# Keep-warm matmuls around the router's rank step, with reordered vector-engine work in the post-FFN norm and the first expert

A Trainium2 kernel in raw Bass, reviewed for correctness before it was run.

## The reference

~~~python
import math
import jax, jax.numpy as jnp
from jax import lax
import numpy as np
D_MODEL = 1024
BATCH = 1
SEQ = 256
DEPTH = 2
GRID_W = 64
CTX_LEN = 256
MIX_WIDTH = D_MODEL
DA_WIDTH = MIX_WIDTH // 2
DA_HEADS = 4
DA_VDIM = DA_WIDTH // DA_HEADS
DA_HEAD_DIM = DA_VDIM // 2
SG_WIDTH = MIX_WIDTH - DA_WIDTH
SG_GROUPS = 4
SG_GROUP_DIM = SG_WIDTH // SG_GROUPS
CHUNK = 128
Q_BLOCK = 128
ROPE_BASE = 10000.0
D_FF = 2816
N_EXPERTS = 8
TOP_K = 2
D_EXPERT = 3584
N_DENSE = (DEPTH + 1) // 2
N_MOE = DEPTH // 2
EPS = 1e-6
IN_COLS = 3 * DA_WIDTH + 2 * SG_WIDTH
kernel_name = "hybrid_diffattn_sgu_moe_dit"
def rmsnorm(x, g):
    xf = x.astype(jnp.float32)
    y = xf * lax.rsqrt(jnp.mean(xf * xf, axis=-1, keepdims=True) + EPS)
    return (y * g.astype(jnp.float32)).astype(x.dtype)
def layernorm(x, g, b):
    xf = x.astype(jnp.float32)
    mu = jnp.mean(xf, axis=-1, keepdims=True)
    var = jnp.mean(jnp.square(xf - mu), axis=-1, keepdims=True)
    y = (xf - mu) * lax.rsqrt(var + EPS)
    return (y * g.astype(jnp.float32) + b.astype(jnp.float32)).astype(x.dtype)
def modulate(h, shift, scale):
    return h * (1 + scale) + shift
def axial_rope_tables(n_tokens, dtype):
    rows = n_tokens // GRID_W
    row = jnp.repeat(jnp.arange(rows, dtype=jnp.float32), GRID_W)
    col = jnp.tile(jnp.arange(GRID_W, dtype=jnp.float32), rows)
    half = DA_HEAD_DIM // 2
    inv = ROPE_BASE ** (-jnp.arange(0, half, 2, dtype=jnp.float32) / half)
    ang_r = row[:, None] * inv
    ang_c = col[:, None] * inv
    ang = jnp.concatenate([ang_r, ang_r, ang_c, ang_c], axis=-1)
    return jnp.cos(ang).astype(dtype), jnp.sin(ang).astype(dtype)
def apply_rope(x, cos, sin):
    xs = x.reshape(x.shape[:-1] + (2, 2, DA_HEAD_DIM // 4))
    rot = jnp.concatenate([-xs[..., 1:2, :], xs[..., 0:1, :]], axis=-2).reshape(x.shape)
    return x * cos[:, None, None, :] + rot * sin[:, None, None, :]
def diff_attention(q, k, v, lam):
    b, sq = q.shape[0], q.shape[1]
    nb = sq // Q_BLOCK
    qb = q.reshape(b, nb, Q_BLOCK, DA_HEADS, 2, DA_HEAD_DIM).transpose(1, 0, 2, 3, 4, 5)
    scale = DA_HEAD_DIM ** -0.5
    def block(qi):
        s = jnp.einsum('bqhmd,bkhmd->bhmqk', qi, k).astype(jnp.float32) * scale
        p = jax.nn.softmax(s, axis=-1)
        w = p[:, :, 0] - lam.astype(jnp.float32) * p[:, :, 1]
        return jnp.einsum('bhqk,bkhe->bqhe', w.astype(v.dtype), v)
    out = lax.map(block, qb)
    return out.transpose(1, 0, 2, 3, 4).reshape(b, sq, DA_HEADS, DA_VDIM)
def diff_head_out(o, subln_g, lambda_init):
    o = rmsnorm(o, subln_g) * (1.0 - lambda_init)
    return o.reshape(o.shape[0], o.shape[1], DA_WIDTH)
def spatial_gating(u, gv, ln_g, ln_b, w_s, b_s):
    b, s, _ = u.shape
    vn = layernorm(gv, ln_g, ln_b)
    vc = vn.reshape(b, s // CHUNK, CHUNK, SG_GROUPS, SG_GROUP_DIM)
    mixed = jnp.einsum('gpq,bcqge->bcpge', w_s, vc) + b_s.T[None, None, :, :, None]
    return u * mixed.reshape(b, s, SG_WIDTH)
def swiglu(h, w1, w3, w2):
    return (jax.nn.silu(h @ w1) * (h @ w3)) @ w2
def moe_swiglu(h, router_w, w1, w3, w2):
    shp = h.shape
    t = h.reshape(-1, shp[-1])
    logits = (t @ router_w).astype(jnp.float32)
    top_v, top_i = lax.top_k(logits, TOP_K)
    top_w = jax.nn.softmax(top_v, axis=-1)
    gates = jnp.sum(jax.nn.one_hot(top_i, N_EXPERTS, dtype=jnp.float32) * top_w[..., None], axis=1)
    gates = gates.astype(h.dtype)
    y = jnp.zeros_like(t)
    for e in range(N_EXPERTS):
        y = y + gates[:, e:e + 1] * swiglu(t, w1[e], w3[e], w2[e])
    return y.reshape(shp)
def split_heads_qkv(p):
    q, k, v = p[..., :DA_WIDTH], p[..., DA_WIDTH:2 * DA_WIDTH], p[..., 2 * DA_WIDTH:3 * DA_WIDTH]
    b, s = p.shape[0], p.shape[1]
    q = q.reshape(b, s, DA_HEADS, 2, DA_HEAD_DIM)
    k = k.reshape(b, s, DA_HEADS, 2, DA_HEAD_DIM)
    v = v.reshape(b, s, DA_HEADS, DA_VDIM)
    return q, k, v
def setup_inputs(seed: int = 0) -> dict:
    key = jax.random.key(seed)
    ks = jax.random.split(key, 28)
    f32 = jnp.float32
    nrm = lambda k, shape, s: (jax.random.normal(k, shape, f32) * s)
    gain = lambda k, shape: 1.0 + 0.05 * jax.random.normal(k, shape, f32)
    D = D_MODEL
    return {
        "x": nrm(ks[0], (BATCH, SEQ, D), 1.0),
        "c": nrm(ks[1], (BATCH, D), 1.0),
        "ctx": nrm(ks[2], (BATCH, CTX_LEN, D), 1.0),
        "c_ctx": nrm(ks[3], (D,), 1.0),
        "ada_w": nrm(ks[4], (DEPTH, D, 6 * D), 0.5 * D ** -0.5),
        "ada_b": nrm(ks[5], (DEPTH, 6 * D), 0.02),
        "pre_mix_g": gain(ks[6], (DEPTH, D)),
        "post_mix_g": gain(ks[7], (DEPTH, D)),
        "pre_ffn_g": gain(ks[8], (DEPTH, D)),
        "post_ffn_g": gain(ks[9], (DEPTH, D)),
        "w_in": nrm(ks[10], (DEPTH, D, IN_COLS), D ** -0.5),
        "w_out": nrm(ks[11], (DEPTH, MIX_WIDTH, D), MIX_WIDTH ** -0.5),
        "lam_q1": nrm(ks[12], (DEPTH, DA_HEAD_DIM), 0.1),
        "lam_k1": nrm(ks[13], (DEPTH, DA_HEAD_DIM), 0.1),
        "lam_q2": nrm(ks[14], (DEPTH, DA_HEAD_DIM), 0.1),
        "lam_k2": nrm(ks[15], (DEPTH, DA_HEAD_DIM), 0.1),
        "subln_g": gain(ks[16], (DEPTH, DA_VDIM)),
        "sg_ln_g": gain(ks[17], (DEPTH, SG_WIDTH)),
        "sg_ln_b": nrm(ks[18], (DEPTH, SG_WIDTH), 0.02),
        "sg_w": nrm(ks[19], (DEPTH, SG_GROUPS, CHUNK, CHUNK), CHUNK ** -0.5),
        "sg_b": 1.0 + nrm(ks[20], (DEPTH, SG_GROUPS, CHUNK), 0.02),
        "ffn_w1": nrm(ks[21], (N_DENSE, D, D_FF), D ** -0.5),
        "ffn_w3": nrm(ks[22], (N_DENSE, D, D_FF), D ** -0.5),
        "ffn_w2": nrm(ks[23], (N_DENSE, D_FF, D), D_FF ** -0.5),
        "router_w": nrm(ks[24], (N_MOE, D, N_EXPERTS), D ** -0.5),
        "moe_w1": nrm(ks[25], (N_MOE, N_EXPERTS, D, D_EXPERT), D ** -0.5),
        "moe_w3": nrm(ks[26], (N_MOE, N_EXPERTS, D, D_EXPERT), D ** -0.5),
        "moe_w2": nrm(ks[27], (N_MOE, N_EXPERTS, D_EXPERT, D), D_EXPERT ** -0.5),
    }
def reference(x, c, ctx, c_ctx, ada_w, ada_b, pre_mix_g, post_mix_g, pre_ffn_g, post_ffn_g,
              w_in, w_out, lam_q1, lam_k1, lam_q2, lam_k2, subln_g, sg_ln_g, sg_ln_b, sg_w, sg_b,
              ffn_w1, ffn_w3, ffn_w2, router_w, moe_w1, moe_w3, moe_w2):
    n_lat = x.shape[1]
    cos, sin = axial_rope_tables(n_lat, x.dtype)
    x_lat, x_ctx = x, ctx
    for l in range(DEPTH):
        last = l == DEPTH - 1
        lambda_init = 0.8 - 0.6 * math.exp(-0.3 * l)
        ms = jnp.split(jax.nn.silu(c) @ ada_w[l] + ada_b[l], 6, axis=-1)
        ms = [m[:, None, :] for m in ms]
        mc = jnp.split(jax.nn.silu(c_ctx) @ ada_w[l] + ada_b[l], 6, axis=-1)
        lam = (jnp.exp(jnp.sum(lam_q1[l] * lam_k1[l])) - jnp.exp(jnp.sum(lam_q2[l] * lam_k2[l]))
               + lambda_init)
        h_lat = modulate(rmsnorm(x_lat, pre_mix_g[l]), ms[0], ms[1])
        h_ctx = modulate(rmsnorm(x_ctx, pre_mix_g[l]), mc[0], mc[1])
        p_lat = h_lat @ w_in[l]
        q_l, k_l, v_l = split_heads_qkv(p_lat)
        q_l = apply_rope(q_l, cos, sin)
        k_l = apply_rope(k_l, cos, sin)
        u_l = p_lat[..., 3 * DA_WIDTH:3 * DA_WIDTH + SG_WIDTH]
        g_l = p_lat[..., 3 * DA_WIDTH + SG_WIDTH:]
        if last:
            p_kv = h_ctx @ w_in[l][:, DA_WIDTH:3 * DA_WIDTH]
            bc, sc = p_kv.shape[0], p_kv.shape[1]
            k_c = p_kv[..., :DA_WIDTH].reshape(bc, sc, DA_HEADS, 2, DA_HEAD_DIM)
            v_c = p_kv[..., DA_WIDTH:].reshape(bc, sc, DA_HEADS, DA_VDIM)
        else:
            p_ctx = h_ctx @ w_in[l]
            q_c, k_c, v_c = split_heads_qkv(p_ctx)
        k_all = jnp.concatenate([k_c, k_l], axis=1)
        v_all = jnp.concatenate([v_c, v_l], axis=1)
        a_lat = diff_head_out(diff_attention(q_l, k_all, v_all, lam), subln_g[l], lambda_init)
        s_lat = spatial_gating(u_l, g_l, sg_ln_g[l], sg_ln_b[l], sg_w[l], sg_b[l])
        o_lat = jnp.concatenate([a_lat, s_lat], axis=-1) @ w_out[l]
        x_lat = x_lat + ms[2] * rmsnorm(o_lat, post_mix_g[l])
        if not last:
            u_c = p_ctx[..., 3 * DA_WIDTH:3 * DA_WIDTH + SG_WIDTH]
            g_c = p_ctx[..., 3 * DA_WIDTH + SG_WIDTH:]
            a_ctx = diff_head_out(diff_attention(q_c, k_c, v_c, lam), subln_g[l], lambda_init)
            s_ctx = spatial_gating(u_c, g_c, sg_ln_g[l], sg_ln_b[l], sg_w[l], sg_b[l])
            o_ctx = jnp.concatenate([a_ctx, s_ctx], axis=-1) @ w_out[l]
            x_ctx = x_ctx + mc[2] * rmsnorm(o_ctx, post_mix_g[l])
        f_lat = modulate(rmsnorm(x_lat, pre_ffn_g[l]), ms[3], ms[4])
        if l % 2 == 0:
            i = l // 2
            y_lat = swiglu(f_lat, ffn_w1[i], ffn_w3[i], ffn_w2[i])
        else:
            i = l // 2
            y_lat = moe_swiglu(f_lat, router_w[i], moe_w1[i], moe_w3[i], moe_w2[i])
        x_lat = x_lat + ms[5] * rmsnorm(y_lat, post_ffn_g[l])
        if not last:
            f_ctx = modulate(rmsnorm(x_ctx, pre_ffn_g[l]), mc[3], mc[4])
            i = l // 2
            if l % 2 == 0:
                y_ctx = swiglu(f_ctx, ffn_w1[i], ffn_w3[i], ffn_w2[i])
            else:
                y_ctx = moe_swiglu(f_ctx, router_w[i], moe_w1[i], moe_w3[i], moe_w2[i])
            x_ctx = x_ctx + mc[5] * rmsnorm(y_ctx, post_ffn_g[l])
    return x_lat
_drawn_inputs = setup_inputs
def setup_inputs(seed=0):
    import zlib
    import numpy as np
    out = dict(_drawn_inputs(seed))
    spreads = {}
    factors = {'lam_k2': 2.872, 'subln_g': 12.689, 'sg_ln_g': 3.564, 'sg_ln_b': 50.725, 'sg_b': 26.969}
    for name, (base, spread) in spreads.items():
        noise = np.random.default_rng([zlib.crc32(name.encode()), seed]).standard_normal(out[name].shape)
        drawn = base * np.exp(spread * noise) if base else spread * noise
        out[name] = __import__('jax').numpy.asarray(drawn.astype(out[name].dtype))
    for name, factor in factors.items():
        out[name] = (out[name] * factor).astype(out[name].dtype)
    return out
~~~

## The kernel before

This version passed the check below.

Parts that the change does not touch are left out, as marked.

~~~python
from contextlib import ExitStack
import math
import numpy as np
import concourse.bass as bass
from concourse import mybir
F32 = mybir.dt.float32
F32R = mybir.dt.float32r
I32 = mybir.dt.int32
U32 = mybir.dt.uint32
ALU = mybir.AluOpType
ACT = mybir.ActivationFunctionType
AX = mybir.AxisListType
P = 128
D = 1024
KD = D // P
NB = 4
NLAT = 2
HEADS = 4
HD = 64
DA = 512
SG = 512
IN = 2560
FF = 2816
NE = 8
DE = 3584
EPS = 1e-6
SCALE = HD ** -0.5
UW = 1024
RAW = 8
RAW_E = 12
ADA_SEQ = [(0, 0, q) for q in range(4)] + [(0, p, h) for p in (3, 4) for h in range(2)]
ADA_AT = {2: 4, 4: 5, 6: 6, 7: 7}
QUARTERS = ((0,), (1, 2), (3,), ())
PARTS = [(0, 2), (1, 0), (1, 1), (0, 5), (1, 3), (1, 4), (1, 2), (1, 5)]
GATES = [i for i, (_, p) in enumerate(PARTS) if p in (2, 5)]
MODS = [i for i in range(len(PARTS)) if i not in GATES]
FFN_SUM = {16: 1, 28: 2, 40: 3, 52: 4, 60: 5}
GROUPS = ((0, 4), (4, 4), (8, 4), (12, 4), (16, 6))
FFN_ACC = {**{i: 1 for i in (*range(4, 12), *range(20, 28), *range(32, 40))}, **{i: 2 for i in (*range(44, 48), *range(56, 60))}}
GATE_STEP = 0
LAST_GATE_STEP = 3
LAG = 2
CAT = (4, 5, 6, 7, 0, 1, 2, 3)
IN_ORDER = (0, 1, 2, 4, 3)
ORDER = {0: (2, 3, 0, 1), 1: (0, 1)}
NORM_AT = {0: 9, 1: 5}
MIX_AT = {0: (10, 11, 13, 15), 1: (7, 8)}
GATE_AT = {0: (11, 12, 14, 16), 1: (8, 9)}
BANK_W, BANK_O, BANK_UG, BANK_MIX = 3, 2, 4, 5
BANK_ADA = BANK_MIX
SPL = 4
AHEAD = SPL - 1
ATS = 6
STEPS = DE // 512
UE = 12 * STEPS
CAP = NLAT * P
XIN_AT = 40
YOUT_AT = 20
C_ID, C_TRIU, C_ONES, C_IOTA, C_SELC, C_COS, C_SIN = 0, 128, 256, 384, 392, 394, 522
C_END = 650
# ... lines 61 to 156 left out
def program(nc, x, c, ctx, c_ctx, ada_w, ada_b, pre_mix_g, post_mix_g, pre_ffn_g, post_ffn_g, w_in, w_out,
# ... lines 158 to 162 left out
    with ExitStack() as stack:
        def sem(name):
            return stack.enter_context(nc.semaphore(name))
# ... lines 166 to 174 left out
        H = end[0]
        hT_hi = place("hT_hi", [P, KD, 512], F32R)
        hT_lo = place("hT_lo", [P, KD, 512], F32R)
        Z = end[0]
# ... lines 179 to 181 left out
        X = end[0]
# ... lines 183 to 191 left out
        A = end[0]
# ... lines 193 to 251 left out
        xrows = nc.dram_tensor("xrows", (NE * CAP, D), F32, kind="Internal").ap()
        yrows = nc.dram_tensor("yrows", (NE * CAP, D), F32, kind="Internal").ap()
        grows = nc.dram_tensor("grows", (len(GATES), 4, 512), F32, kind="Internal").ap()
        ps = stack.enter_context(nc.psum_tensor("ps", [P, 8, 512], F32))
# ... lines 256 to 264 left out
        S = {}
# ... lines 266 to 310 left out
        ADA = 6
# ... lines 312 to 321 left out
        def scores(l, t):
            first = 0 if t % 2 == 0 else 6
            return ps[:, first:first + 2, 0:512 if items[l][t][0] < NLAT else 256]
        def turn_bank(c, bank):
            return ADA + 1 if c < 4 else bank
# ... lines 327 to 334 left out
        NSMALL = 16 * 11
# ... lines 336 to 343 left out
        def _(sp):
# ... lines 345 to 372 left out
            def experts(turn):
# ... lines 374 to 382 left out
                if turn:
                    keep_y(NE - 1, 0)
                def expert(e, first, last):
                    for i, (w, s, n) in enumerate(expert_units()):
                        if first and turn and i == 0:
                            take_x(0)
                        if i == XIN_AT and not last:
                            if first and not turn:
                                sp.wait_ge(sg("x sent"), 16 * 2 * NLAT)
                            take_x(e + 1)
                        if i == YOUT_AT and not first:
                            keep_y(e - 1)
                        sp.wait_ge(lo_done, e * UE + (NS0 + base + i - RAW_E + 1))
# ... lines 396 to 513 left out
        def _(pe):
# ... lines 515 to 562 left out
            def acc_turn(i, bank):
# ... lines 564 to 566 left out
                m.then_inc(sg("acc T"), 1)
            def keep_warm(n, out):
                for i in range(n):
                    pe.matmul(out, ident, ident, start=True, stop=True)
            def turn_h(key, nb, ks=range(KD)):
                for b in range(nb):
                    if key == "ffn1":
                        keep_warm(12 if b else 6, ps[:, 7, P * b:P * b + P])
                    pe.wait_ge(sg("xn " + key), b + 1)
                    for k in ks:
# ... lines 577 to 843 left out
                                        m = mm3(ps[:, 2 * wi + ci, :], h[:, kk, P * ci:P * ci + P], lo[:, kk, P * ci:P * ci + P],
                                                hT_hi[:, k, :], hT_lo[:, k, :], k == 0, k == KD - 1)
                                m.then_inc(unit_used, 1)
                    for n2 in range(2):
                        us = at["w2", g, n2]
                        if n2 == 0 and 12 * g + 4 in FFN_SUM:
                            part = FFN_SUM[12 * g + 4]
                            if part in MODS:
                                pe.wait_ge(sg("silu"), c0 + gc)
                                acc_turn(part, 1)
                                pe.wait_ge(sg("arow"), len(ADA_SEQ) + MODS.index(part) + 1)
                            else:
                                pe.wait_ge(sg("gate row"), GATES.index(part) + 1)
                        if 12 * g + 2 * gc + n2 * len(us) in FFN_SUM:
                            pe.wait_ge(sg("silu"), c0 + gc)
                            acc_sum(FFN_SUM[12 * g + 2 * gc + n2 * len(us)], 0)
                        if n2 == 1 and 12 * g + 2 * gc in FFN_SUM:
                            acc_turn(FFN_SUM[12 * g + 2 * gc], 1)
                        def product(i, b):
                            h, lo = (view(t, us[i]) for t in split_at(us[i].s))
                            if i == 0 and 2 * g + n2 > 0:
                                pe.wait_ge(sg("y sum"), NB * (2 * g + n2 - 1) + b + 1)
                            for kk in range(2):
                                a = (c0 + 2 * i + kk) % ATS
                                m = mm3(ps[:, 4 + b, :], at_hi[:, a, P * b:P * b + P], at_lo[:, a, P * b:P * b + P],
                                        h[:, kk, :], lo[:, kk, :], i == 0 and kk == 0, i == len(us) - 1 and kk == 1)
                            if i == len(us) - 1 and b < NB - 1:
                                m.then_inc(sg("y part"), 1)
                            return m
                        if g == len(groups) - 1 and n2:
                            for b in range(NB):
                                for i, u in enumerate(us):
                                    if b == 0:
                                        pe.wait_ge(lo_done, u.s + 1)
                                    m = product(i, b)
                                    if b == NB - 1:
                                        m.then_inc(unit_used, 1)
                        else:
                            for i, u in enumerate(us):
                                pe.wait_ge(lo_done, u.s + 1)
                                pe.wait_ge(sg("AT"), c0 + 2 * i + 2)
                                for b in range(NB):
                                    m = product(i, b)
                                m.then_inc(unit_used, 1)
            def route():
                pe.wait_ge(sg("ws in"), 16 * 3)
                for k in range(KD):
                    pe.wait_ge(sg("hT32 ffn1"), k + 1)
                    m = pe.matmul(ps[0:NE, 0, 0:NLAT * P], rw[:, k, :], hT32_late[:, k, 0:NLAT * P], start=(k == 0), stop=(k == KD - 1))
                m.then_inc(sg("logits"), 1)
                for tb in range(NLAT):
                    if tb:
                        pe.wait_ge(sg("logits"), 2)
                        for half in range(NLAT):
                            m = pe.transpose(ps[:, half, 0:NE], by_expert[0:NE, half, :], ident[0:NE, 0:NE])
                        m.then_inc(sg("logits"), 1)
                    for k in range(KD):
                        m = pe.transpose(ps[:, 4 + 2 * tb + k // 4, P * (k % 4):P * (k % 4) + P], hT32_late[:, k, P * tb:P * tb + P], ident)
                    m.then_inc(sg("hT ps ffn1"), 1)
                pe.wait_ge(sg("route consts"), 1)
                pe.matmul(ps[:, 2, P:2 * P], ones_r[:, :], triu_r[:, :], start=True, stop=True)
                pe.wait_ge(sg("mask"), 1)
                pe.matmul(ps[:, 2, 8:16], ones_r[:, :], mask_r[:, 0:8], start=True, stop=False)
                pe.matmul(ps[:, 2, 8:16], triu_r[:, :], mask_r[:, 8:16], start=False, stop=True)
                pe.matmul(ps[:, 2, 0:8], triu_r[:, :], mask_r[:, 0:8], start=True, stop=True).then_inc(sg("ranks"), 1)
                pe.matmul(ps[:, 3, 0:8], ones_r[:, :], mask_r[:, 0:8], start=True, stop=False)
                pe.matmul(ps[:, 3, 0:8], ones_r[:, :], mask_r[:, 8:16], start=False, stop=True).then_inc(sg("ranks"), 1)
            def gather_first():
                pe.wait_ge(sg("hrow"), NLAT)
                pe.wait_ge(sg("perm"), NLAT)
                for k in range(KD):
                    for tb in range(NLAT):
                        m = pe.matmul(ps[:, 4 + k // 4, P * (k % 4):P * (k % 4) + P], hrow[:, tb, P * k:P * k + P], perm[:, tb, :],
                                      start=(tb == 0), stop=(tb == NLAT - 1))
                    if k % 4 == 3:
                        m.then_inc(sg("gathered"), 1)
            def turn_last():
                pe.wait_ge(sg("flag set"), 1)
                pe.wait_ge(sg("perm"), 2 * NLAT)
                for tb in range(NLAT):
                    m = pe.transpose(ps[:, 6, P * tb:P * tb + P], perm_last[:, tb, :], ident)
                m.then_inc(sg("ranks"), 1)
            def last_rows():
                pe.wait_ge(sg("gap exp"), 2)
                for tb in range(NLAT):
                    for half in range(2):
                        if tb == 0 and half:
                            pe.wait_ge(sg("y copied"), NE)
                        pe.matmul(ps[:, 2 * tb + half, :], turned_last[:, tb, :], ysb[:, 512 * half:512 * half + 512],
                                  start=True, stop=True).then_inc(sg("last rows"), 1)
            def gather(count):
                pe.wait_ge(sg("xe in"), count)
                for k in range(KD):
                    m = pe.transpose(ps[:, 2 + k // 4, P * (k % 4):P * (k % 4) + P], xe[:, P * k:P * k + P], ident)
                    if k % 4 == 3:
                        m.then_inc(sg("gathered"), 1)
            def experts(turn):
                base = NS0 + turn * NE * UE
                if turn:
                    gather(16 * NE * turn)
                else:
                    gather_first()
                def expert(e, first, last):
                    def took(s):
                        return e * UE + (base + s + 1)
                    def up(s, w):
                        for n in range(4):
                            i = (end_w1, end_w3)[w](s) - 3 + n
                            pe.wait_ge(lo_done, took(i))
                            if s + w == 0 and n % 2 == 0:
                                pe.wait_ge(sg("he"), e * 2 + (2 * NE * turn + 1 + n // 2))
                            for kk in range(2):
                                k = 2 * n + kk
                                r = [t[:, (base + i) % SPL, 512 * kk:512 * kk + 512] for t in (w_hi, w_lo)]
                                m = mm3(ps[:, 2 * (s % 2) + w, :], he_hi[:, k, :], he_lo[:, k, :], *r, k == 0, k == KD - 1)
                            m.then_inc(unit_used, 1)
                    def turn_a(s):
                        pe.wait_ge(sg("ae32"), e * STEPS + (STEPS * NE * turn + s + 1))
                        for j in range(4):
                            m = pe.transpose(ps[:, 4 + s % 2, P * j:P * j + P], ae32[:, s % 2, P * j:P * j + P], ident)
                        m.then_inc(sg("ae ps"), 1)
                    def down(s):
                        pe.wait_ge(sg("ae"), e * STEPS + (STEPS * NE * turn + s + 1))
                        for n in range(4):
                            if s == STEPS - 2 and n == 3:
                                turn_a(STEPS - 1)
                            i = end_w2(s) - 3 + n
                            pe.wait_ge(lo_done, took(i))
                            for n2 in range(2):
                                r = [t[:, (base + i) % SPL, 512 * n2:512 * n2 + 512] for t in (w_hi, w_lo)]
# ... lines 974 to 976 left out
                    for s in range(STEPS):
# ... lines 978 to 980 left out
                        up(s, 1)
                        if s == 0 and first and turn == 0:
                            turn_last()
                        if s == 1 and not (first and turn == 0):
                            pe.wait_ge(sg("y copied"), e + NE * turn)
                        if s:
# ... lines 987 to 999 left out
            for l in range(2):
# ... lines 1001 to 1003 left out
                if l == 0:
                    turn_block("ffn0", 2)
                    keep_warm(12, pair_at("ffn0", 1, 0)[:, P:2 * P])
                    turn_block("ffn0", 3)
                    ffn()
# ... lines 1009 to 1018 left out
        def _(act):
# ... lines 1020 to 1097 left out
            def norm_after_ffn():
                first = first_units["mix1"]
                ffn_square(1, 0)
                ffn_square(1, 1)
# ... lines 1102 to 1106 left out
                ffn_square(1, 2)
                split_upto(first + 1)
                modulate_pair("mix1", 1, 0, 0, range(2))
                ffn_square(1, 3)
                modulate_pair("mix1", 1, 0, 0, (2, 3))
                post_root_pair(1)
                split_upto(first + 2)
                modulate_pair("mix1", 1, 0, 0, (4, 5))
                split_upto(first + 3)
                modulate_pair("mix1", 1, 0, 0, (6, 7))
                pre_square("mix1", 1, 0, 2)
                split_upto(first + 4)
                pre_root("mix1", 2)
                pre_square("mix1", 1, 0, 3)
                pre_root("mix1", 3)
                split_upto(first + 5)
                modulate_pair("mix1", 1, 0, 1, range(4))
                split_upto(first + 6)
                modulate_pair("mix1", 1, 0, 1, range(4, KD))
            for l in range(2):
# ... lines 1127 to 1286 left out
            def experts(turn):
                base = turn * NE * UE
                split_he(2 * NE * turn, 2 if turn else 4)
                if turn == 0:
                    act.wait_ge(sg("gap"), NLAT)
                    act.activation(rs[:, 82:84], rs[:, 80:82], ACT.Exp).then_inc(sg("gap exp"), 1)
                    act.activation(st2[:, 127:128], cst[:, C_ONES:C_ONES + 1], ACT.Silu)
                def expert(e, first, last):
                    done = [AHEAD + 1 if first and turn == 0 else 0]
                    def split_to(i1):
                        for i in range(done[0], min(i1, UE - 1) + 1):
                            split_expert_unit(i, e, base)
                        done[0] = max(done[0], i1 + 1)
                    split_to(AHEAD)
                    if not first:
                        act.wait_ge(unit_used, e * UE + (NS0 + base))
                        copy_y(e * 16 + 16 * (NE * turn - 1))
# ... lines 1304 to 1358 left out
        def _(dve):
# ... lines 1360 to 1477 left out
            def pre_mean(key, b):
                dve.wait_ge(sg("ss " + key), b + 1)
                dve.tensor_scalar(st[:, 4 + b:5 + b], st[:, b:b + 1], 1.0 / D, EPS, ALU.mult, ALU.add).then_inc(sg("ms " + key), 1)
            def pre_scale(key, b):
                dve.wait_ge(sg("rt " + key), b + 1)
                link(dve.reciprocal(st[:, 12 + b:13 + b], st[:, 8 + b:9 + b]))
                dve.tensor_scalar(xn[:, b, :], xs[:, b, :], st[:, 12 + b:13 + b], None, ALU.mult).then_inc(sg("xn " + key), 1)
            def prenorm(key, nb, update):
                for t in range(nb + 2):
                    if t < nb:
                        update(t)
                    if 1 <= t <= nb:
                        pre_mean(key, t - 1)
                    if t >= 2:
                        pre_scale(key, t - 2)
            def split_h(key, ks):
                for k in ks:
                    dve.wait_ge(sg("hT32 " + key), k + 1)
                    link(dve.tensor_copy(hT_hi[:, k, :], hT32(key)[:, k, :]))
                    dve.tensor_tensor(hT_lo[:, k, :], hT32(key)[:, k, :], hT_hi[:, k, :].bitcast(F32), ALU.subtract)\
                        .then_inc(sg("hT " + key), 1)
            def split_pair(key, p, ks):
                o = slice(256 * p, 256 * p + 256)
                for k in ks:
                    dve.wait_ge(sg("hT32 " + key), KD * p + k + 1)
                    link(dve.tensor_copy(hT_hi[:, k, o], hT32(key)[:, k, o]))
                    dve.tensor_tensor(hT_lo[:, k, o], hT32(key)[:, k, o], hT_hi[:, k, o].bitcast(F32), ALU.subtract)\
                        .then_inc(sg("hT " + key), 1)
            def post_gates(key, half, which, dst, srcs, blocks):
                layer, n = int(key[-1]), len(srcs)
                dve.wait_ge(sg("gates in"), gates_in[gate_for[key]])
                for b in blocks:
                    dve.wait_ge(sg("ss " + key), half * n + b + 1)
                    o = slice(512 * half, 512 * half + 512)
                    dve.tensor_tensor(dst[:, b, o], srcs[b], gg[:, gate_at(layer, which, b // NLAT), o], ALU.mult)\
                        .then_inc(sg("z " + key), 1)
            def ffn_gates(half, blocks):
                post_gates("pf0", half, 1, y0, [y0[:, b, 512 * half:512 * half + 512] for b in range(NB)], blocks)
            def post_mean_pair(p):
                o, q = slice(20 + 2 * p, 22 + 2 * p), slice(16 + 2 * p, 18 + 2 * p)
                dve.wait_ge(sg("ss pf0"), NB + 2 * p + 2)
                link(dve.tensor_tensor(st[:, o], st[:, q], st[:, o], ALU.add))
                dve.tensor_scalar(st[:, o], st[:, o], 1.0 / D, EPS, ALU.mult, ALU.add).then_inc(sg("ms pf0"), 1)
            def post_root_pair(p):
                dve.wait_ge(sg("rt pf0"), p + 1)
                link(dve.reciprocal(st[:, 28 + 2 * p:30 + 2 * p], st[:, 24 + 2 * p:26 + 2 * p]))
                dve.wait_ge(sg("z pf0 context" if p else "z pf0"), 4)
            def ffn_add(g, n2, b):
                y = y0[:, b, 512 * n2:512 * n2 + 512]
                if b < NB - 1:
                    dve.wait_ge(sg("y part"), (NB - 1) * (2 * g + n2) + b + 1)
                else:
                    dve.wait_ge(unit_used, last_s(("w2", g, n2)) + 1)
                if g == 0:
                    dve.tensor_copy(y, ps[:, 4 + b, :]).then_inc(sg("y sum"), 1)
                else:
                    dve.wait_ge(sg("y sum"), NB * (2 * (g - 1) + n2) + b + 1)
                    dve.tensor_tensor(y, y, ps[:, 4 + b, :], ALU.add).then_inc(sg("y sum"), 1)
            def norm_after_ffn():
                first = first_units["mix1"]
                update = residual(y0, "x ffn")
                post_root_pair(0)
                last = len(groups) - 1
                update(0)
                update(1)
                pre_mean("mix1", 0)
                ffn_add(last, 1, 2)
                pre_scale("mix1", 0)
                pre_mean("mix1", 1)
                split_upto(first + 1)
                pre_scale("mix1", 1)
                ffn_add(last, 1, 3)
                part_columns(FFN_SUM[12 * last + 2 * groups[last][1]], 1)
                split_pair("mix1", 0, (0, 1))
                post_mean_pair(1)
                split_pair("mix1", 0, (2, 3))
                split_upto(first + 2)
                split_pair("mix1", 0, (4, 5))
                split_upto(first + 3)
                split_pair("mix1", 0, (6, 7))
                post_root_pair(1)
                update(2)
                update(3)
                split_upto(first + 4)
                pre_mean("mix1", 2)
                pre_scale("mix1", 2)
                pre_mean("mix1", 3)
                pre_scale("mix1", 3)
                split_upto(first + 5)
                split_pair("mix1", 1, range(4))
                split_upto(first + 6)
                split_pair("mix1", 1, range(4, KD))
            def residual(src, done):
                def update(b):
                    dve.scalar_tensor_tensor(out=xs[:, b, :], in0=src[:, b, :], scalar=st[:, 28 + b:29 + b], in1=xs[:, b, :],
                                             op0=ALU.mult, op1=ALU.add).then_inc(sg(done), 1)
                    if done != "final x":
                        dve.wait_ge(sg(done), b + 1)
                return update
            def rope(l, b, t):
                cos = cst[:, C_COS + HD * b:C_COS + HD * b + HD].unsqueeze(1).to_broadcast([P, 8, HD])
                sin = cst[:, C_SIN + HD * b:C_SIN + HD * b + HD].rearrange("p (r f i) -> p r f i", r=2, f=2)
                src, tmp, turned = proj[:, b, DA * t:DA * t + DA], rtmp[:, 0:DA], rtmp[:, DA:2 * DA]
                pair = src.rearrange("p (h r f i) -> p h r f i", r=2, f=2, i=16)
                tv = tmp.rearrange("p (h r f i) -> p h r f i", r=2, f=2, i=16)
                dve.tensor_tensor(turned.rearrange("p (h d) -> p h d", d=HD), src.rearrange("p (h d) -> p h d", d=HD), cos, ALU.mult)
                for f in range(2):
                    link(dve.tensor_tensor(tv[:, :, :, f, :], pair[:, :, :, 1 - f, :],
                                           sin[:, :, f, :].unsqueeze(1).to_broadcast([P, 8, 2, 16]), ALU.mult))
                dve.tensor_tensor(src, turned, tmp, ALU.add).then_inc(sg("rope"), 1)
                dve.wait_ge(sg("rope"), 2 * NLAT * l + NLAT * t + b + 1)
            def spatial_stats(l, b):
                link(dve.bn_stats(st2[:, 104:110], proj[:, b, 4 * DA:5 * DA]))
                link(dve.bn_aggr(st[:, 48 + 2 * b:50 + 2 * b], st2[:, 104:110]))
            def spatial_root(l, nb):
                dve.tensor_scalar(st[:, 40:40 + nb], st[:, 49:49 + 2 * nb:2], EPS, None, ALU.add).then_inc(sg("ln ms"), 1)
            def project_in(l):
                for jn, j in enumerate(IN_ORDER[:2]):
                    for n, u in enumerate(at["in", l, j]):
                        split_upto(u.s + AHEAD)
                        if jn == 1 and n >= NLAT:
                            dve.wait_ge(sg("proj%d" % l), proj_n[l][0])
                            rope(l, n - NLAT, 0)
                split_upto(at["in", l, IN_ORDER[2]][3].s)
                dve.wait_ge(sg("proj%d" % l), proj_n[l][1])
                for b in range(NLAT):
                    rope(l, b, 1)
                split_upto(at["in", l, IN_ORDER[3]][3].s)
                if l == 0:
                    lambdas()
            def gate(l, i):
                b = out_blocks(l)[i]
# ... lines 1610 to 1731 left out
            def route():
# ... lines 1733 to 1736 left out
                dve.tensor_copy(ones_r[:, :], ones).then_inc(sg("route consts"), 1)
                link(dve.tensor_scalar(first_slot.rearrange("p (t e) -> p t e", e=NE), iota[:, 0:NE].unsqueeze(1).to_broadcast([P, NLAT, NE]),
                                       float(CAP), -1.0, ALU.mult, ALU.add))
                dve.wait_ge(sg("logits"), 1)
                dve.tensor_copy(by_expert[0:NE, :, :], ps[0:NE, 0, 0:NLAT * P].rearrange("e (t n) -> e t n", t=NLAT)).then_inc(sg("logits"), 1)
                dve.wait_ge(sg("logits"), 3)
                link(dve.tensor_copy(lg.rearrange("p (t e) -> p t e", e=NE), ps[:, 0:NLAT, 0:NE]))
                for tb in range(NLAT):
                    o = slice(8 * tb, 8 * tb + 8)
                    link(dve.max(mx[:, o], lg[:, o]))
                    link(dve.max_index(idx[:, tb, :], mx[:, o], lg[:, o]))
                link(dve.tensor_copy(idf, idx[:, :, :].rearrange("p t e -> p (t e)")))
                for tb in range(NLAT):
                    for j in range(2):
                        link(dve.tensor_scalar(oh[:, j, tb, :], iota[:, 0:8], idf[:, 8 * tb + j:8 * tb + j + 1], None, ALU.is_equal))
                    dve.tensor_tensor(rs[:, 80 + tb:81 + tb], mx[:, 8 * tb + 1:8 * tb + 2], mx[:, 8 * tb:8 * tb + 1], ALU.subtract)\
                        .then_inc(sg("gap"), 1)
                dve.tensor_tensor(mask_r[:, :], rs[:, 48:64], rs[:, 64:80], ALU.add).then_inc(sg("mask"), 1)
                dve.wait_ge(sg("ranks"), 1)
                rank0 = rs[:, 32:34]
                link(dve.tensor_tensor(rank0, ps[:, 2, 0:2 * NE:NE], mask_r[:, 0:2 * NE:NE].bitcast(F32), ALU.mult))
                for tb in range(NLAT):
                    dve.tensor_scalar(perm[:, tb, :], ps[:, 2, P:2 * P], rank0[:, tb:tb + 1], None, ALU.is_equal).then_inc(sg("perm"), 1)
                slot = rs[:, 112:128]
                link(dve.tensor_tensor(slot, ps[:, 2, 0:16], first_slot, ALU.add))
                chosen = rs[:, 0:32]
                link(dve.tensor_tensor(chosen.rearrange("p (j n) -> p j n", j=2), rs[:, 48:80].rearrange("p (j n) -> p j n", j=2),
                                       slot.unsqueeze(1).to_broadcast([P, 2, 16]), ALU.mult))
                link(dve.tensor_reduce(rs[:, 92:96], chosen.rearrange("p (n e) -> p n e", e=NE), AX.X, ALU.add))
                dve.tensor_copy(dest[:, :], rs[:, 92:96]).then_inc(sg("dest"), 1)
                dve.wait_ge(sg("ranks"), 2)
                link(dve.tensor_reduce(rs[:, 90:91], ps[:, 3, 0:8], AX.X, ALU.max))
                dve.tensor_copy(flag[:, :], rs[:, 90:91]).then_inc(sg("flag set"), 1)
                dve.wait_ge(sg("flag set"), 1)
            def token_gates():
                rank_last = rs[:, 34:36]
                link(dve.tensor_tensor(rank_last, ps[:, 2, NE - 1:2 * NE:NE], mask_r[:, NE - 1:2 * NE:NE].bitcast(F32), ALU.mult))
                for tb in range(NLAT):
                    dve.tensor_scalar(perm_last[:, tb, :], ps[:, 2, P:2 * P], rank_last[:, tb:tb + 1], None, ALU.is_equal)
                dve.wait_ge(sg("gap exp"), 1)
                link(dve.tensor_scalar(rs[:, 84:86], rs[:, 82:84], 1.0, None, ALU.add))
                link(dve.reciprocal(rs[:, 86:88], rs[:, 84:86]))
                link(dve.tensor_tensor(rs[:, 88:90], rs[:, 86:88], rs[:, 82:84], ALU.mult))
                once, part, others, last = rs[:, 36:37], rs[:, 0:4], rs[:, 4:8], rs[:, 8:10]
                link(dve.tensor_scalar(once, rs[:, 90:91], P + 0.5, None, ALU.is_le))
                link(dve.scalar_tensor_tensor(out=part, in0=rs[:, 48 + NE - 1:80:NE], scalar=once, in1=rs[:, 86:90], op0=ALU.mult, op1=ALU.mult))
                link(dve.tensor_tensor(last, part[:, 0:2], part[:, 2:4], ALU.add))
                for tb in range(NLAT):
                    dve.tensor_scalar(perm_last[:, tb, :], perm_last[:, tb, :], last[:, tb:tb + 1], None, ALU.mult).then_inc(sg("perm"), 1)
                link(dve.tensor_tensor(others, rs[:, 86:90], part, ALU.subtract))
            def split_he(n, bank=2):
                for half in range(2):
                    dve.wait_ge(sg("he hi"), n + (half + 1))
                    he = he_hi[:, 4 * half:4 * half + 4, :].bitcast(F32)
                    dve.tensor_tensor(he_lo[:, 4 * half:4 * half + 4, :], ps[:, bank + half, :].rearrange("p (k t) -> p k t", t=P), he,
                                      ALU.subtract).then_inc(sg("he"), 1)
            def experts(turn):
                base = turn * NE * UE
                split_he(2 * NE * turn, 2 if turn else 4)
                if turn == 0:
                    split_lo(NS0 + AHEAD, expert_raw(AHEAD), NS0 + AHEAD + 1)
                    token_gates()
                def expert(e, first, last):
                    done = [AHEAD + 1 if first and turn == 0 else 0]
                    def split_to(i1):
                        for i in range(done[0], min(i1, UE - 1) + 1):
                            split_lo(NS0 + base + i, expert_raw(i), e * UE + (NS0 + base + i + 1))
                        done[0] = max(done[0], i1 + 1)
                    split_to(AHEAD)
                    def lo_a(s):
                        dve.wait_ge(sg("ae hi"), e * STEPS + (STEPS * NE * turn + s + 1))
                        dve.tensor_tensor(ae_lo[:, s % 2, :], ps[:, 4 + s % 2, :], ae_hi[:, s % 2, :].bitcast(F32), ALU.subtract)\
                            .then_inc(sg("ae"), 1)
                    for s in range(STEPS):
                        split_to(end_w1(s) + AHEAD)
                        if s:
                            lo_a(s - 1)
                        split_to(end_w3(s) + AHEAD)
                        dve.wait_ge(sg("silu e"), e * STEPS + (STEPS * NE * turn + s + 1))
                        dve.wait_ge(unit_used, e * UE + (NS0 + base + end_w3(s) + 1))
                        dve.tensor_tensor(ae32[:, s % 2, :], sge[:, s % 2, :], ps[:, 2 * (s % 2) + 1, :], ALU.mult)\
                            .then_inc(sg("ae32"), 1)
                        if s == 0 and first and turn == 0:
                            dve.wait_ge(sg("ranks"), 3)
                            dve.tensor_copy(turned_last[:, :, :], ps[:, 6, 0:NLAT * P].rearrange("p (t n) -> p t n", t=NLAT))
                        if s:
                            split_to(end_w2(s - 1) + AHEAD - (s == STEPS - 1))
                    lo_a(STEPS - 1)
                    split_to(UE - 1)
                    if not last:
                        split_he(e * 2 + (2 * NE * turn + 2))
                expert(0, True, False)
                if turn == 0:
                    busiest.append(dve.value_load(flag[0:1, 0:1], min_val=0, max_val=NLAT * P))
                with dve.Fori(1, NE - 1) as e:
                    expert(e, False, False)
                expert(NE - 1, False, True)
            prenorm("mix0", NB, lambda b: None)
            for c in range(4):
                ada_copy(c, ADA)
                ada_finish(c, ADA)
                if c == 0:
                    take(at["in", 0, IN_ORDER[0]][c].k + 1)
                split_h("mix0", (2 * c, 2 * c + 1))
                if c:
                    take(at["in", 0, IN_ORDER[0]][c].k + 1)
            for l in range(2):
                nb = len(out_blocks(l))
                project_in(l)
                attend(l)
                split_cat(l, nb, range(4, KD))
                split_upto(last_s(("out", l, 1)))
                key = "pm%d" % l
                post_gates(key, 0, 0, zmix, [ps[:, 2 * b, :] for b in out_blocks(l)], out_blocks(l))
                for b in out_blocks(l):
                    dve.wait_ge(sg("ss " + key), nb + b + 1)
                    link(dve.tensor_tensor(st[:, 20 + b:21 + b], st[:, 16 + b:17 + b], st[:, 20 + b:21 + b], ALU.add))
                    dve.tensor_scalar(st[:, 20 + b:21 + b], st[:, 20 + b:21 + b], 1.0 / D, EPS, ALU.mult, ALU.add)\
                        .then_inc(sg("ms " + key), 1)
                    dve.tensor_tensor(zmix[:, b, 512:1024], ps[:, 2 * b + 1, :], gg[:, gate_at(l, 0, b // NLAT), 512:1024], ALU.mult)\
                        .then_inc(sg("z " + key), 1)
                    dve.wait_ge(sg("rt " + key), b + 1)
                    link(dve.reciprocal(st[:, 28 + b:29 + b], st[:, 24 + b:25 + b]))
                    dve.wait_ge(sg("z " + key), nb + b + 1)
                    if l == 0:
                        dve.wait_ge(s_x, 16 * 2 * NB)
                    residual(zmix, "x mix%d" % l)(b)
                    if l == 0 and b >= 2:
                        split_pair("ffn0", 0, (0, 1) if b == 2 else (4, 5))
                    pre_mean("ffn%d" % l, b)
                    if l == 0 and b == 2:
                        split_pair("ffn0", 0, (2,))
                    pre_scale("ffn%d" % l, b)
                    if l == 0 and b == 2:
                        split_upto(first_units["ffn0"])
                        split_pair("ffn0", 0, (3,))
                if l == 0:
# ... lines 1874 to 1928 left out
_INS = ['x', 'c', 'ctx', 'c_ctx', 'ada_w', 'ada_b', 'pre_mix_g', 'post_mix_g', 'pre_ffn_g', 'post_ffn_g', 'w_in',
        'w_out', 'lam_q1', 'lam_k1', 'lam_q2', 'lam_k2', 'subln_g', 'sg_ln_g', 'sg_ln_b', 'sg_w', 'sg_b', 'ffn_w1',
        'ffn_w3', 'ffn_w2', 'router_w', 'moe_w1', 'moe_w3', 'moe_w2']
def kernel(**inputs):
# ... lines 1933 to 1941 left out
    for name, a in arrays.items():
        args.append(nc.dram_tensor(name, a.shape, _mybir.dt.from_np(a.dtype), kind="ExternalInput").ap())
    args.append(nc.dram_tensor("out_0", (1, NLAT * P, D), _mybir.dt.float32, kind="ExternalOutput").ap())
# ... lines 1945 to 1948 left out
~~~

## The change

The change fills idle stretches of the tensor engine around the layer-1 routing with throwaway identity matmuls, so that the array clock stays up for the gather and the first expert. It issues the second `mix1` normalisation before the weight splits, so that the transposes of the first token pair can start earlier. It also moves `token_gates()` behind the first splits of expert 0, so that `up(0, 1)` gets its first weights sooner and the gate arithmetic runs in its shadow.

~~~diff
--- before.py
+++ after.py
@@ -901,15 +901,17 @@
                         m = pe.transpose(ps[:, 4 + 2 * tb + k // 4, P * (k % 4):P * (k % 4) + P], hT32_late[:, k, P * tb:P * tb + P], ident)
                     m.then_inc(sg("hT ps ffn1"), 1)
                 pe.wait_ge(sg("route consts"), 1)
                 pe.matmul(ps[:, 2, P:2 * P], ones_r[:, :], triu_r[:, :], start=True, stop=True)
+                keep_warm(7, ps[:, 3, 2 * P:3 * P])
                 pe.wait_ge(sg("mask"), 1)
                 pe.matmul(ps[:, 2, 8:16], ones_r[:, :], mask_r[:, 0:8], start=True, stop=False)
                 pe.matmul(ps[:, 2, 8:16], triu_r[:, :], mask_r[:, 8:16], start=False, stop=True)
                 pe.matmul(ps[:, 2, 0:8], triu_r[:, :], mask_r[:, 0:8], start=True, stop=True).then_inc(sg("ranks"), 1)
                 pe.matmul(ps[:, 3, 0:8], ones_r[:, :], mask_r[:, 0:8], start=True, stop=False)
                 pe.matmul(ps[:, 3, 0:8], ones_r[:, :], mask_r[:, 8:16], start=False, stop=True).then_inc(sg("ranks"), 1)
             def gather_first():
+                keep_warm(3, ps[:, 3, 2 * P:3 * P])
                 pe.wait_ge(sg("hrow"), NLAT)
                 pe.wait_ge(sg("perm"), NLAT)
                 for k in range(KD):
                     for tb in range(NLAT):
@@ -1543,10 +1545,10 @@
                 pre_mean("mix1", 0)
                 ffn_add(last, 1, 2)
                 pre_scale("mix1", 0)
                 pre_mean("mix1", 1)
+                pre_scale("mix1", 1)
                 split_upto(first + 1)
-                pre_scale("mix1", 1)
                 ffn_add(last, 1, 3)
                 part_columns(FFN_SUM[12 * last + 2 * groups[last][1]], 1)
                 split_pair("mix1", 0, (0, 1))
                 post_mean_pair(1)
@@ -1794,9 +1796,8 @@
                 base = turn * NE * UE
                 split_he(2 * NE * turn, 2 if turn else 4)
                 if turn == 0:
                     split_lo(NS0 + AHEAD, expert_raw(AHEAD), NS0 + AHEAD + 1)
-                    token_gates()
                 def expert(e, first, last):
                     done = [AHEAD + 1 if first and turn == 0 else 0]
                     def split_to(i1):
                         for i in range(done[0], min(i1, UE - 1) + 1):
@@ -1808,8 +1809,10 @@
                         dve.tensor_tensor(ae_lo[:, s % 2, :], ps[:, 4 + s % 2, :], ae_hi[:, s % 2, :].bitcast(F32), ALU.subtract)\
                             .then_inc(sg("ae"), 1)
                     for s in range(STEPS):
                         split_to(end_w1(s) + AHEAD)
+                        if s == 0 and first and turn == 0:
+                            token_gates()
                         if s:
                             lo_a(s - 1)
                         split_to(end_w3(s) + AHEAD)
                         dve.wait_ge(sg("silu e"), e * STEPS + (STEPS * NE * turn + s + 1))
~~~

## The check

The check is the build for the chip, then a run in the instruction-level simulator with its race detector on. The run must end, and the outputs must be finite and agree with the reference within bounds. The ways it can end:

A. it passes
B. a data race: two accesses to the same memory (SBUF, PSUM or DRAM) that nothing orders, a PSUM bank conflict among them
C. a semaphore race: a wait that different increments can meet, or an increment or clear that is not ordered with a wait and can change what the wait sees
D. deadlock or hang: instructions wait on each other for ever, whether the build finds the cycle, the simulator stops, or the run times out
E. NaN or inf turns up in an output or on the way
F. wrong values: finite, but they differ from the reference by more than the check allows
G. a read of memory that was never written or still holds another tile's data, or an access out of bounds
H. the build refuses the kernel: no space, an operand or instruction that the hardware rules do not allow, or a check of the builder such as low-precision accumulation
I. the chip stops the program with an error

## The review, before the run

**`keep_warm(3, ps[:, 3, 2 * P:3 * P])` in `gather_first` (least trusted).**
- The last routing matmuls write `ps[:, 3, 0:8]` and raise `ranks` to 2. The vector engine then reads that bank: `dve.wait_ge(sg("ranks"), 2)`, then `dve.tensor_reduce(rs[:, 90:91], ps[:, 3, 0:8], AX.X, ALU.max)`.
- The three new matmuls sit ahead of both waits in `gather_first`. The last visible wait on the vector engine before them is `mask` 1, long before that read.
- The first wait that covers the read is `pe.wait_ge(sg("flag set"), 1)` in `turn_last`, after step 0's up projections. Nothing visible between `route` and `gather_first` orders the two.
- Columns 256..383 and 0..7 are disjoint, so no value is overwritten. They share bank 3 on all four quadrants, however. The Trainium skill's PSUM page says that two engines on one bank and quadrant collide even at different columns.
- The window is real. After `ranks` 1 the vector engine runs about seven small instructions, two of them 128-wide from PSUM, roughly a microsecond. Three fp32 128-column matmuls take a similar time.
- The old code keeps these engines apart by bank: the totals go to bank 3 while bank 2 is read, the gather goes to banks 4 and 5, and `turn_last` to bank 6. Banks 0 and 1 were free here, because `mask` orders the `lg` reads.

**`keep_warm(7, ...)` in `route`.** This is safe. Bank 3's earlier readers finish before `xn ffn1` and `hT32 ffn1`, which the tensor engine has waited for. The next reader needs `ranks` 2, which comes after these matmuls in program order.

**Written bits.** `start=True` clears bits, not data. The two-matmul group in `ps[:, 3, 0:8]` is opened after the first warm-up and closed before the second, so the maximum is still right.

**`token_gates()` moved.**
- It still runs once: `s == 0 and first and turn == 0`.
- It reads `ps[:, 2, ...]`. Step 0 writes banks 0 and 1 through `2 * (s % 2) + w`. Bank 2 is first written by `up(1, 0)`, after `turn_last` has waited for `perm` = 4 (two increments in `route`, two here).
- Deadlock: `split_to(end_w1(0) + AHEAD)` needs slots that `up(0, 0)` frees, and `up(0, 0)` needs only `he` and units already split. `up(0, 1)` needs later splits, which follow `token_gates`; that needs only `gap exp`, which the scalar engine raises before its expert loop. `ranks` 3 is awaited after `perm` 4 is raised. There is no cycle.
- `perm_last`, `others` and `last` are written later but before their visible consumers. The splits moved ahead of them do not touch `rs`.

**`pre_scale("mix1", 1)` moved.**
- It waits for `rt mix1` 2, which needs `ms mix1` 2 from `pre_mean("mix1", 1)` just above it.
- The scalar engine must already produce this root before `modulate_pair("mix1", 1, 0, 0, range(2))`. By the visible sequence it belongs in the omitted lines before `ffn_square(1, 2)`, whose input `ffn_add(last, 1, 2)` is already done. No cycle shows.
- `xn` 2 no longer implies that `ffn_square(1, 2)` has finished. `ffn_square(1, 3)` was already unordered against the last of the first pair's transposes, so likely no PSUM hazard is added. A scratch output in `xn[:, 1, :]` would be one, and nothing suggests it.
- `ffn_add(last, 1, 3)` and `part_columns` follow this call in both orders.

**Other.** Shapes match: 128 by 128 fp32 into 128 columns of one bank. No semaphore gains or loses an increment. The warm columns are never read. The arithmetic is unchanged.

The doubt is whether the race detector judges PSUM by bank or by byte. The kernel's strict separation of banks suggests by bank.

Chances: A 0.37, B 0.54, C 0.01, D 0.03, E 0.01, F 0.02, G 0.01, H 0.01, I 0.00.

Forecast: B

## The result

The version failed with a data race.

~~~text
PsumBankConflict: PSUM bank conflict (core 0): DVE READ(ps) and the earlier PE WRITE(ps) both use PSUM bank 3, partitions 0-31, and nothing orders them: the earlier instruction is PE instruction #3395 and engine DVE is only synchronized with PE instructions through #3392. Two engines may not access one 2048-byte PSUM bank within the same 32-partition quadrant at the same time, reads included and whether or not their bytes overlap (here partitions 0-127 on PE and 0-127 on DVE): the bank is one single-ported RAM per partition and the hardware does not arbitrate. On trn2 the NEFF runs to completion and NRT reports TRAINIUM_NC_ERROR_TYPE_PSUM_COLLISION (NRT_EXEC_COMPLETED_WITH_ERR, code 1004), a colliding read can return corrupted data and a colliding Activation or DVE write is mostly dropped; measured for every pairing of a PE write, an Activation read or write and a DVE read or write in one block, clean across quadrants and across banks. Order the two with a semaphore wait, or put them on different banks. (neuron-cc's scheduler fences such pairs, in a pass concourse does not run; Tile serializes the accesses to each PSUM bank.)
Prior Instruction I-6605 :  PE Matmult out=[dt.float32@ps_set+1792:[[4096, 128], [1, 128]]] in=[dt.float32@cst_56_set:[[650, 128], [1, 128]], dt.float32@cst_56_set:[[650, 128], [1, 128]]] start_tensor_calc=True stop_tensor_calc=True tile_size=(128, 128) tile_position=(0, 0) 
Current Instruction I-16092 : DVE TensorReduce wait:S[ranks]>=2 out=[dt.float32@rs_66_set+90:[[128, 128], [1, 1]]] in=[dt.float32@ps_set+1536:[[4096, 128], [1, 8]]] op=AluOpType.max axis=AxisListType.X  update:S[dve_ch]++1
~~~

## The repair

A later version passed the same check. Against the failing version:

~~~diff
--- before.py
+++ after.py
@@ -904,19 +904,19 @@
                 pe.matmul(ps[:, 2, P:2 * P], ones_r[:, :], triu_r[:, :], start=True, stop=True)
                 keep_warm(7, ps[:, 3, 2 * P:3 * P])
                 pe.wait_ge(sg("mask"), 1)
                 pe.matmul(ps[:, 2, 8:16], ones_r[:, :], mask_r[:, 0:8], start=True, stop=False)
                 pe.matmul(ps[:, 2, 8:16], triu_r[:, :], mask_r[:, 8:16], start=False, stop=True)
                 pe.matmul(ps[:, 2, 0:8], triu_r[:, :], mask_r[:, 0:8], start=True, stop=True).then_inc(sg("ranks"), 1)
                 pe.matmul(ps[:, 3, 0:8], ones_r[:, :], mask_r[:, 0:8], start=True, stop=False)
                 pe.matmul(ps[:, 3, 0:8], ones_r[:, :], mask_r[:, 8:16], start=False, stop=True).then_inc(sg("ranks"), 1)
             def gather_first():
-                keep_warm(3, ps[:, 3, 2 * P:3 * P])
+                keep_warm(3, ps[:, 0, 2 * P:3 * P])
                 pe.wait_ge(sg("hrow"), NLAT)
                 pe.wait_ge(sg("perm"), NLAT)
                 for k in range(KD):
                     for tb in range(NLAT):
                         m = pe.matmul(ps[:, 4 + k // 4, P * (k % 4):P * (k % 4) + P], hrow[:, tb, P * k:P * k + P], perm[:, tb, :],
                                       start=(tb == 0), stop=(tb == NLAT - 1))
                     if k % 4 == 3:
                         m.then_inc(sg("gathered"), 1)
             def turn_last():
~~~

## Why

**The fault.** `gather_first` opens with `keep_warm(3, ps[:, 3, 2 * P:3 * P])`, with no wait in front of it. These three matmuls write bank 3, which the vector engine is still due to read.

**Matching the message to the code.** A bank holds 512 fp32 values, so `ps_set+1792` is 3 * 512 + 256: bank 3, column 256. That is the start of `ps[:, 3, 2 * P:3 * P]`. Both matmul inputs are `cst` at offset 0, and `C_ID` is 0, so they are the identity. The earlier access is therefore a warm-up matmul.

The later access is a `TensorReduce` with `wait:S[ranks]>=2`, reading `ps_set+1536`, which is bank 3, column 0. That is `dve.tensor_reduce(rs[:, 90:91], ps[:, 3, 0:8], AX.X, ALU.max)`.

**Which warm-up it is.** Both new calls write the same columns, but program order separates them.
- The seven matmuls in `route` come before the matmul that raises `ranks` to 2. The tensor engine completes its matmuls in order, so `dve.wait_ge(sg("ranks"), 2)` covers them.
- The three in `gather_first` come after that matmul, so the wait says nothing about them.

The numbers agree. The vector engine is synchronised through PE instruction #3392 and the offender is #3395, three further on. That fits the third matmul of `keep_warm(3, ...)` directly behind `route`'s last matmul. Lines between the two calls are left out, so this numbering is a fit and not a proof; the program-order argument does not need it.

**Why nothing orders the pair.**
1. The tensor engine finishes `ps[:, 3, 0:8]` and raises `ranks` to 2.
2. It goes on into the three warm-ups. Its waits on `hrow` and `perm` come only after them.
3. The vector engine may still be in the seven instructions that follow its wait for `ranks` 1. It reads bank 3 whenever it gets there.
4. The first printed tensor-engine wait shown to cover this read is the one on `he` in `up(0, 0)`, because the vector engine raises `he` in `split_he`, after its `route` code. That wait comes after the warm-ups, and `pe.wait_ge(sg("flag set"), 1)` in `turn_last` comes later still.

Columns 256..383 and 0..7 are disjoint, but the conflict is counted per bank and 32-partition quadrant. Both accesses span all 128 partitions.

**The repair.** Its one changed line is `keep_warm(3, ps[:, 0, 2 * P:3 * P])`. Bank 0's routing readers are the copy into `by_expert` and the copy into `lg`. Both precede the `mask_r` instruction that raises `mask` in the vector engine's code, and `route` has already passed `pe.wait_ge(sg("mask"), 1)`. The next visible writer of bank 0 is `up(0, 0)`, on the tensor engine itself, and it opens its group with `k == 0`. The dummy writes therefore land on a bank that no other engine is using. This removes the conflicting access; it does not merely quiet the check.

**What has nothing to do with it.** The repaired version keeps `keep_warm(7, ps[:, 3, 2 * P:3 * P])`, the earlier `pre_scale("mix1", 1)` and the moved `token_gates()`, and it passed. None of these is the cause.

**Not settled.** Waiting for `flag set` in front of the three warm-ups would also order the pair, but could delay the gather; this is not run. Whether the two accesses overlap in time on a chip is also not run.

## On a chip

Yes, if the two overlap in time: the Trainium skill's page "PSUM — Partial Sum Buffer" reports that a tensor-engine write and a vector-engine read in one bank and quadrant raise `PSUM_COLLISION` even at disjoint columns, end the run with status 1004, and can corrupt the read. By the code, a corrupted maximum in `rs[:, 90:91]` would reach `flag`, which `value_load` reads, and the `once` test in `token_gates`. No chip run of this kernel is shown, so how often they overlap is open.

## The review in hindsight

The review named the failing line, the conflicting read and the letter. The deciding step was to ask which later tensor-engine wait covers the `tensor_reduce` on bank 3. It named `flag set` in `turn_last` as the first. The `he` wait in `up(0, 0)` covers the read sooner, but it too comes after the warm-ups, so the conclusion stands. It also separated the two calls correctly, clearing the one in `route` because it precedes `ranks` 2 in program order, and the repaired version confirms that. Its remark that banks 0 and 1 were free because of `mask` is the repair.

One real weakness is the weight given to "whether the race detector judges PSUM by bank or by byte". That doubt left 0.37 on a pass, although the review had itself cited the skill's statement that disjoint columns of a bank still collide. The time estimates ("roughly a microsecond") were not needed either: an unordered pair is a fault whatever the likely overlap.

## What to carry to other kernels

When adding dummy matmuls to keep the array busy, treat their output as a real PSUM write. List every other engine's pending read or write of that bank, and find what orders each one against the dummy matmuls, such as a tensor-engine wait ahead of them that covers it, or that engine's own wait on a semaphore raised by a later matmul. Disjoint columns give no protection, because the conflict is per bank and 32-partition quadrant. The same filler call can be safe at one point and unsafe a few lines later: a semaphore raised by a matmul covers what the tensor engine issued before it, and nothing issued after it.
